# A change to a kernel

A Trainium2 kernel in raw Bass. Each change is traced through the code before it is run; then its result is given, and at the end why.

## The inputs

From the reference program:

~~~python
D_MODEL = 1024
BATCH = 1
SEQ = 256
DEPTH = 1
POOL_WINDOWS = (2, 4, 8, 16)
POOL_GROUPS = 4
POOL_GROUP_DIM = 128
POOL_WIDTH = POOL_GROUPS * POOL_GROUP_DIM
SB_HEADS = 8
SB_HEAD_DIM = 64
SB_WIDTH = SB_HEADS * SB_HEAD_DIM
Q_BLOCK = 128
IN_COLS = POOL_WIDTH + 3 * SB_WIDTH + 2 * D_MODEL
N_EXPERTS = 32
TOP_K = 4
D_EXPERT = D_MODEL
SWIGLU_LIMIT = 7.0
SWIGLU_ALPHA = 1.702
EXPERT_BLOCK = 256
EPS = 1e-6
kernel_name = "hybrid_pool_stickbreaking_moe_block"
_drawn_inputs = setup_inputs
def setup_inputs(seed: int = 0) -> dict:
    key = jax.random.key(seed)
    ks = jax.random.split(key, 20)
    f32 = jnp.float32
    nrm = lambda k, shape, fan_in: jax.random.normal(k, shape, f32) * (fan_in ** -0.5)
    L = DEPTH
    return {
        "x": jax.random.normal(ks[0], (BATCH, SEQ, D_MODEL), f32),
        "norm1_g": 1.0 + 0.05 * jax.random.normal(ks[1], (L, D_MODEL), f32),
        "w_in": nrm(ks[2], (L, D_MODEL, IN_COLS), D_MODEL),
        "q_norm_g": 1.0 + 0.05 * jax.random.normal(ks[3], (L, SB_HEAD_DIM), f32),
        "k_norm_g": 1.0 + 0.05 * jax.random.normal(ks[4], (L, SB_HEAD_DIM), f32),
        "w_pool_grp": nrm(ks[5], (L, POOL_GROUPS, POOL_GROUP_DIM, POOL_GROUP_DIM), POOL_GROUP_DIM),
        "pool_scale": 1.0 + 0.1 * jax.random.normal(ks[6], (L, POOL_WIDTH), f32),
        "w_pool_up": nrm(ks[7], (L, POOL_WIDTH, D_MODEL), POOL_WIDTH),
        "w_attn_up": nrm(ks[8], (L, SB_WIDTH, D_MODEL), SB_WIDTH),
        "w_out": nrm(ks[9], (L, D_MODEL, D_MODEL), D_MODEL),
        "norm2_g": 1.0 + 0.05 * jax.random.normal(ks[10], (L, D_MODEL), f32),
        "w_router": nrm(ks[11], (L, D_MODEL, N_EXPERTS), D_MODEL),
        "b_router": 0.01 * jax.random.normal(ks[12], (L, N_EXPERTS), f32),
        "w_gate_up": nrm(ks[13], (L, N_EXPERTS, D_MODEL, 2 * D_EXPERT), D_MODEL),
        "b_gate_up": 0.01 * jax.random.normal(ks[14], (L, N_EXPERTS, 2 * D_EXPERT), f32),
        "w_down": nrm(ks[15], (L, N_EXPERTS, D_EXPERT, D_MODEL), D_EXPERT),
        "b_down": 0.01 * jax.random.normal(ks[16], (L, N_EXPERTS, D_MODEL), f32),
    }
def setup_inputs(seed=0):
    import zlib
    import numpy as np
    out = dict(_drawn_inputs(seed))
    spreads = {}
    factors = {'b_router': 3.474, 'b_gate_up': 8.0, 'b_down': 8.0, 'q_norm_g': 3.04}
    for name, (base, spread) in spreads.items():
        noise = np.random.default_rng([zlib.crc32(name.encode()), seed]).standard_normal(out[name].shape)
        drawn = base * np.exp(spread * noise) if base else spread * noise
        out[name] = __import__('jax').numpy.asarray(drawn.astype(out[name].dtype))
    for name, factor in factors.items():
        out[name] = (out[name] * factor).astype(out[name].dtype)
    return out
~~~

## The kernel

This version passes the check below. Parts that the changes do not touch are left out, as marked.

~~~python
from contextlib import ExitStack
import concourse.bass as bass
from concourse import mybir
P = 128
ALU = mybir.AluOpType
ACT = mybir.ActivationFunctionType
F32 = mybir.dt.float32
F32R = mybir.dt.float32r
BF16 = mybir.dt.bfloat16
I32 = mybir.dt.int32
U32 = mybir.dt.uint32
AX_X = mybir.AxisListType.X
WINDOWS = (2, 4, 8, 16)
TOP_K = 4
LIMIT = 7.0
ALPHA = 1.702
EPS = 1e-6
FAR = 1000.0
TAKEN = 3.0e38
MASKED = -1.0e30
def hybrid_block_kernel(nc, x, norm1_g, w_in, q_norm_g, k_norm_g, w_pool_grp, pool_scale, w_pool_up,
                        w_attn_up, w_out, norm2_g, w_router, b_router, w_gate_up, b_gate_up, w_down,
                        b_down, out):
    D = x.shape[2]
    S = x.shape[1]
    T = S // P
    KD = D // P
    E = w_router.shape[2]
    HD = q_norm_g.shape[1]
    HEADS = w_attn_up.shape[1] // HD
    PAIRS = HEADS // 2
    G = len(WINDOWS)
    BLK = 512
    FH = D // 2
    SLOTS = 64
    MAX_OVER = S * TOP_K // SLOTS
    ITEMS = E + MAX_OVER
    COLS = ITEMS + 2
    NSLOT = 2 * KD
    NDOWN = KD // 2
    NGATE = KD // 2
    PAD = max(WINDOWS)
    EARLY = 5
# ... lines 44 to 47 left out
    with ExitStack() as ctx:
        def sb(name, shape, dt=F32):
            return ctx.enter_context(nc.sbuf_tensor(name, shape, dt))
        def sem(name):
            return ctx.enter_context(nc.semaphore(name))
        ring_at = (nc.sbuf_base + 31) // 32 * 32
        gate_ring = sb("gate_ring", [P, NSLOT, 2 * D])
# ... lines 55 to 75 left out
        item_table = sb("item_table", [1, COLS + 2], I32)
        def carve(area, lo, *dims, dt=F32):
            n = 1
            for d in dims:
# ... lines 80 to 89 left out
        NRAW, NHI, BW = 5, 2, KD * BLK
        HW = BW // 2
        HI_AT, PR_AT = 6, 5
        def buffer(name, at, dt):
            return nc.alloc_sbuf_tensor_at(name, [P, BW], dt, offset=ring_at + at * BW * 4)
        raw = [buffer(f"raw{j}", j, F32) for j in range(NRAW)]
# ... lines 96 to 120 left out
        UW = PAD + S
        uT = carve(area_m, 0, G, UW)
        rows = carve(area_m, 0, P)
        mid_up = carve(area_m, 0, 2 * D, dt=BF16)[0:E]
        qn = carve(area_m, 1088, T, BLK)
        kn = carve(area_m, 2176, T, BLK)
        sumA = carve(area_m, 1088, G, UW)
        sumB = carve(area_m, 2176, G, UW)
        gate_p = carve(area_m, 1088, KD, S)
        vn = carve(area_m, 3264, T, BLK)
        qT = carve(area_m, 4288, PAIRS, S)
        stage_up = carve(area_m, 3264, 2 * D)[0:E]
# ... lines 133 to 172 left out
        bank = [ctx.enter_context(nc.psum_tensor(f"bank{i}", [P, 512], F32)) for i in range(8)]
        acc, (glu_b, lin_b, y_b, t_b) = bank[0:4], bank[4:8]
        s_x = [sem(f"x_loaded{t}") for t in range(T)]
        s_small, s_rw = sem("small_loaded"), sem("gains_loaded")
        s_g1, s_cols2 = sem("first_gains_loaded"), sem("all_cols_ready")
        s_bias = sem("biases_loaded")
        BLOCKS = ["q", "k", "v", "u", "gp0", "gp1", "pool_up", "ga0", "ga1", "attn_up", "out0", "out1"]
        s_load = [[sem(f"raw{j}_half{h}_loaded") for h in range(2)] for j in range(NRAW)]
        s_hi, s_lo = sem("first_parts_done"), sem("rests_done")
        s_unit, s_ev, s_ga = sem("unit_done"), sem("unit_evacuated"), sem("attn_gate_ready")
# ... lines 183 to 191 left out
        s_rows, s_cols = sem("rows_transposed"), sem("cols_ready")
        s_proj, s_first = sem("projected"), sem("first_half_projected")
        s_qkn, s_vn, s_tr, s_qk = sem("qk_normed"), sem("v_ready"), sem("qk_transposed"), sem("qk_ready")
        s_dT = sem("pool_diff_ready")
# ... lines 196 to 198 left out
        s_oh, s_oT, s_mrg = sem("attnT_hi"), sem("attnT_ready"), sem("merged_ready")
        s_wo, s_x1 = sem("out_proj_done"), sem("x1_ready")
        s_hnT, s_hT2, s_hT3 = sem("x1_transposed"), sem("router_in_by_dve"), sem("router_in_by_act")
        s_back, s_sum = sem("x1_back_in_sum"), sem("moe_sum_done")
        s_swapped = sem("places_swapped")
# ... lines 204 to 230 left out
        NROWS = ROW_K + 1
        UNITS = [("u", 0), ("u", 1), ("gp0", 0), ("gp0", 1), ("mix", 0), ("mix", 1), ("gp1", 0), ("gp1", 1)] \
            + [("pool_up", j) for j in range(4)] + [("ga0", 0), ("ga0", 1), ("ga1", 0), ("ga1", 1)] \
            + [("attn_up", j) for j in range(4)]
        STEP = {0: 0, 1: 1, 2: 2, 3: 3, 6: 4, 7: 5}
        def used(b, h):
            if b == 0:
                return s_proj, 2
            if BLOCKS[b] == "k":
                return (s_first, 2) if h == 0 else (s_proj, 4)
            if BLOCKS[b] == "v":
                return s_proj, 6
            if BLOCKS[b] in ("out0", "out1"):
                return (s_first, b - 7) if h == 0 else (s_wo, 2 * b - 18)
            unit = UNITS.index((BLOCKS[b], 0))
            if BLOCKS[b] in ("pool_up", "attn_up"):
                return s_unit, unit + 2 * h + 2
            return s_unit, unit + h + 1
        BOTH, ONE, TWO = slice(0, 2), slice(0, 1), slice(1, 2)
        HI_OF = {0: (4, BOTH), 3: (5, ONE), 5: (5, TWO), 6: (6, BOTH), 8: (7, BOTH), 10: (8, ONE), 12: (8, TWO),
                 13: (9, ONE), 14: (9, TWO), 15: (10, ONE), 16: (10, TWO), 18: (11, ONE)}
        LO_OF = {0: (4, BOTH), 3: (5, ONE), 5: (5, TWO), 6: (6, BOTH), 9: (7, ONE), 10: (7, TWO), 11: (8, ONE),
                 13: (8, TWO), 14: (9, ONE), 15: (9, TWO), 17: (10, ONE)}
        FIRST_CHUNKS = [slice(0, 1), slice(1, 2)] + [slice(k, k + 2) for k in range(2, KD, 2)]
        def pieces(b):
            if b == 0:
                return [(ks.start * BLK, (ks.stop - ks.start) * BLK, i + 1) for i, ks in enumerate(FIRST_CHUNKS)]
            before = 1 + KD // 2 + 2 * (b - 1)
            return [(i * HW, HW, before + i + 1) for i in range(2)]
        def unit_wait(eng, n):
            eng.wait_ge(s_ev, n + 1)
        PROJ = (6, 2, 4)
        TR = (0, 6)
        def xT_of(k):
            return bank[5][:, 0:S] if k == 0 else bank[k // 2][:, (k % 2) * S:(k % 2 + 1) * S]
        def head_bank(h):
            return 2 * (h // 2 % 3) + h % 2
        SLOT = ((4, 5, 6, 7, 8, 9, 10, 11), (0, 1, 12, 13, 2, 3, 14, 15))
        IN_ROWS = [s // 2 for s in (8, 10) + SLOT[1][::2]]
        LOADS = [[1 + (c in IN_ROWS) for c in range(NSLOT // 2)],
                 [1 + (c in IN_ROWS or c in (SLOT[0][0] // 2, SLOT[0][2] // 2)) for c in range(NSLOT // 2)]]
        @block.sync
        def _(sp):
            for t in range(T):
                sp.dma_start(x_sb[:, t], x_t[:, t]).then_inc(s_x[t], 16)
            def load_block(b):
                n = BLOCKS[b]
                if n in col_of:
                    src = w_in_b[col_of[n]]
                elif n.startswith("out"):
                    src = w_out[0].rearrange("(k p) (b n) -> b p k n", p=P, n=BLK)[int(n[3])]
                else:
                    src = {"pool_up": w_pool_up, "attn_up": w_attn_up}[n][0].rearrange("(k p) n -> p k n", p=P)
                cn = src.shape[2] // 2
                for h in range(2):
                    if b >= NRAW:
                        sp.wait_ge(*used(b - NRAW, h))
                    sp.dma_start(raw[b % NRAW][:, h * HW:(h + 1) * HW].rearrange("p (k n) -> p k n", n=cn),
                                 src[:, :, h * cn:(h + 1) * cn]).then_inc(s_load[b % NRAW][h], 16)
            for c, ks in enumerate(FIRST_CHUNKS):
                sp.dma_start(raw[0][:, ks.start * BLK:ks.stop * BLK].rearrange("p (k n) -> p k n", n=BLK),
                             w_in_b[col_of["q"]][:, ks, :]).then_inc(s_block0[c], 16)
            sp.dma_start(grp_w, w_pool_grp[0].rearrange("g c d -> c g d")).then_inc(s_small, 16)
            for b in range(1, NRAW):
                load_block(b)
            sp.dma_start(router_w[:], w_router[0].rearrange("(k p) e -> p k e", p=P)).then_inc(s_small, 16)
            sp.dma_start(router_b[:], b_router[0:1, :].to_broadcast([P, E])).then_inc(s_small, 16)
            with nc.allow_non_contiguous_dma(reason="one gain per partition and chunk, 4 KB in all"):
                sp.dma_start(pair_gain[:].rearrange("p (c j) -> p c j", j=2),
                             norm2_g[0].rearrange("(c p j) -> p c j", p=P, j=2)).then_inc(s_g2, 16)
            for b in range(NRAW, len(BLOCKS)):
                if b == 10:
                    sp.wait_ge(s_o, HEADS)
                    sp.dma_start(stage_up, b_gate_up[0]).then_inc(s_bias, 16)
                    sp.dma_start(stage_down, b_down[0]).then_inc(s_bias, 16)
                load_block(b)
            def gate_to(half, c):
                s = SLOT[half][2 * c]
                return gate_ring[:, s:s + 2, :].rearrange("p j n -> p (j n)"), s_gl[s // 2]
            def load_gate(e, half, c):
                dst, done = gate_to(half, c)
                sp.dma_start(dst, w_gate_up[0, e, 2 * c * P:2 * (c + 1) * P, :].rearrange("(p j) n -> p (j n)", j=2)) \
                  .then_inc(done, 16)
            def load_gate_at(e, half, c):
                dst, done = gate_to(half, c)
                sp.dma_start(dst, w_gate_up[0, bass.ds(e, 1), 2 * c * P:2 * (c + 1) * P, :]
                             .rearrange("a (p j) n -> p (a j n)", j=2)).then_inc(done, 16)
            def down_to(c):
                return down_ring[:, c].rearrange("p j n -> p (j n)")
            def load_down(e, c):
                sp.dma_start(down_to(c), w_down[0, e, 2 * c * P:2 * (c + 1) * P, :]
                             .rearrange("(p j) n -> p (j n)", j=2)).then_inc(s_dl[c], 16)
            def down_src(e, c):
                return w_down[0, bass.ds(e, 1), 2 * c * P:2 * (c + 1) * P, :] \
                    .rearrange("a (p j) n -> p (a j n)", j=2)
            for c in range(NDOWN // 2):
                sp.dma_start(early_down[:, c].rearrange("p j n -> p (j n)"),
                             w_down[0, 1, 2 * c * P:2 * (c + 1) * P, :].rearrange("(p j) n -> p (j n)", j=2)) \
                  .then_inc(s_early, 16)
            def load_gate_rows(e, s, j):
                half = 0 if s in SLOT[0] else 1
                c = SLOT[half].index(s) // 2
                sp.dma_start(gate_ring[:, s, :],
                             w_gate_up[0, e, 2 * c * P:2 * (c + 1) * P, :].rearrange("(p j) n -> p j n", j=2)[:, j]) \
                  .then_inc(s_gl[s // 2], 16)
            sp.wait_ge(*used(7, 1))
            load_gate(0, 0, 0)
            sp.wait_ge(s_unit, UNITS.index(("pool_up", 3)) + 1)
            load_gate_rows(0, 10, 0)
            sp.wait_ge(*used(8, 1))
            load_gate(0, 0, 1)
            sp.wait_ge(*used(9, 0))
            load_gate_rows(0, 8, 0)
            sp.wait_ge(s_z, HEADS)
            load_down(0, 2)
            sp.wait_ge(s_bdown, 1)
            load_down(0, 3)
            sp.wait_ge(*used(9, 1))
            load_gate_rows(0, 9, 1)
            load_gate_rows(0, 11, 1)
            for b in (10, 11):
                for h in range(2):
                    sp.wait_ge(*used(b, h))
                    for s in SLOT[1][4 * (b - 10) + h:4 * (b - 10) + 4:2]:
                        load_gate_rows(1, s, h)
            sp.wait_ge(s_lg, T)
            load_down(0, 0)
            sp.wait_ge(s_parts, 2 * T)
            load_down(0, 1)
            for k in range(4):
                sp.wait_ge(s_gu, k + 1)
                load_gate_rows(2, SLOT[0][k], k % 2)
            for half in range(2):
                for c in range(NGATE):
                    if half == 0 and c < 2:
                        continue
                    sp.wait_ge(s_gu, half * KD + 2 * c + 2)
                    load_gate(2 + half, half, c)
            for c in range(NDOWN // 2, NDOWN):
                sp.wait_ge(s_du, c + 1)
                load_down(1, c)
            for c in range(NDOWN):
                sp.wait_ge(s_du, c + 1 if c < NDOWN // 2 else NDOWN + c + 1)
                load_down(2, c)
            with sp.Fori(2, EARLY) as i:
                for half in range(2):
                    for c in range(NGATE):
                        sp.wait_ge(s_gu, (i - 1) * (2 * KD) + (half * KD + 2 * c + 2))
                        load_gate_at(2 * i + half, half, c)
                    for c in range(NDOWN):
                        sp.wait_ge(s_du, (i - 1) * (2 * NDOWN) + (half * NDOWN + c + 1))
                        sp.dma_start(down_to(c), down_src(2 * i + half - 1, c)).then_inc(s_dl[c], 16)
            for c in range(NDOWN):
                sp.wait_ge(s_du, (2 * EARLY - 2) * NDOWN + c + 1)
                load_down(2 * EARLY - 1, c)
            sp.wait_ge(s_ids, 1)
            final = sp.value_load(item_table[0:1, COLS:COLS + 1], min_val=E // 2 - 1, max_val=ITEMS // 2 - 1)
            before = sp.value_load(item_table[0:1, COLS + 1:COLS + 2], min_val=E // 2 - 2, max_val=ITEMS // 2 - 2)
            def item(n):
                return sp.value_load(item_table[0:1, bass.ds(n, 1)], min_val=0, max_val=E - 1)
            def gate_of(e, previous, half):
                for c in range(NGATE):
                    sp.wait_ge(s_gu, previous * (2 * KD) + (half * KD + 2 * c + 2))
                    load_gate_at(e, half, c)
            def down_of(e, previous, half):
                for c in range(NDOWN):
                    sp.wait_ge(s_du, previous * (2 * NDOWN) + ((half + 1) * NDOWN + c + 1))
                    sp.dma_start(down_to(c), down_src(e, c)).then_inc(s_dl[c], 16)
# ... lines 399 to 414 left out
        def _(pool):
            order = [0]
            def link(ins):
                order[0] += 1
                ins.then_inc(s_pool, 1)
                pool.wait_ge(s_pool, order[0])
            consts = [0]
            def const(ins):
                consts[0] += 1
                ins.then_inc(s_const, 1)
                pool.wait_ge(s_const, consts[0])
            def select(view, compare, fill, mult=1, step=-1, base=0, n=P):
                return nc.gpsimd.affine_select(out=view, in_=view, compare_op=compare, fill=fill, base=base,
                                               pattern=[[step, n]], channel_multiplier=mult)
            def power(dst, src, n):
                return nc.gpsimd.tensor_tensor(dst, src, tiny[:, 6:7].to_broadcast([P, n]), ALU.pow)
            link(nc.gpsimd.memset(ident[:], 0.0))
            const(select(ident[:], ALU.not_equal, 1.0))
# ... lines 433 to 460 left out
            pool.wait_ge(s_rstd, 4)
            pool.wait_ge(s_wo, 2 * T)
            pool.wait_ge(s_bready, 1)
            const(nc.gpsimd.iota(o_j, pattern=[[1, MAX_OVER]], base=0, channel_multiplier=0,
# ... lines 465 to 471 left out
        N_CONST = 15
        @block.scalar
        def _(act):
            act.dma_start(rows[ROW_G1:ROW_G1 + KD, :], norm1_g[0].rearrange("(k p) -> k p", p=P)).then_inc(s_g1, 16)
            for r, src in ((ROW_G2, norm2_g), (ROW_PS, pool_scale)):
                n = src.shape[1] // P
                act.dma_start(rows[r:r + n, :], src[0].rearrange("(k p) -> k p", p=P)).then_inc(s_rw, 16)
            for r, src in ((ROW_Q, q_norm_g), (ROW_K, k_norm_g)):
                act.dma_start(rows[r:r + 1, :].rearrange("o (h d) -> o h d", d=HD),
                              src.unsqueeze(1).to_broadcast([1, 2, HD])).then_inc(s_rw, 16)
            act.wait_ge(s_const, 1)
            nc.scalar.activation(tiny[:, 10:11], ident[:, 0:1], ACT.Copy)
            def split(b, which=slice(0, None)):
                for lo, n, number in pieces(b)[which]:
                    h = lo // HW
                    if b >= NHI:
                        act.wait_ge(*used(b - NHI, h))
                    if b == 0:
                        act.wait_ge(s_block0[number - 1], 16)
                    else:
                        act.wait_ge(s_load[b % NRAW][h], 16 * ((b if b % NRAW else b - NRAW) // NRAW) + 16)
                    nc.scalar.activation(w_hi[b % NHI][:, lo:lo + n], raw[b % NRAW][:, lo:lo + n], ACT.Copy) \
                        .then_inc(s_hi, 1)
            for n in range(1 + KD // 2):
                if n >= 2:
                    split(0, slice(n, n + 1))
                for k in range(KD)[FIRST_CHUNKS[n]]:
                    if k == 0:
                        act.wait_ge(s_cols, 1)
                    if k < 2 or k % 2 == 0:
                        act.wait_ge(s_xT, k + 1 if k < 2 else k // 2 + 2)
                    nc.scalar.activation(act_in[:, 0, k, :], xT_of(k), ACT.Copy,
                                         scale=cols[:, ROW_G1 + k:ROW_G1 + k + 1]).then_inc(s_hTh, 1)
# ... lines 505 to 592 left out
            def rounded(t):
                for n in range(2):
                    nc.scalar.activation(parts[:, t, n * FH:(n + 1) * FH], x1[:, t, n * FH:(n + 1) * FH], ACT.Copy,
                                         scale=tiny[:, 4 + t:5 + t]).then_inc(s_p1, 1)
            def rounded_rest(t, n):
                act.wait_ge(s_rest, 2 * t + n + 1)
                nc.scalar.activation(parts[:, t, D + n * FH:D + (n + 1) * FH], rest[t][:, n * FH:(n + 1) * FH],
                                     ACT.Copy).then_inc(s_p1, 1)
            def x1_back(t):
                for n in range(2):
                    nc.scalar.activation(acc[2 * t + n][:], x1[:, t, n * FH:(n + 1) * FH], ACT.Copy).then_inc(s_back, 1)
            for t in range(T):
                act.wait_ge(s_x1, t + 1)
# ... lines 606 to 670 left out
            for t in range(T):
                act.wait_ge(s_sum, t + 1)
                nc.scalar.activation(out_sb[:, 2 * t + 1], acc[2 * t + 1][:], ACT.Copy).then_inc(s_outa, 1)
        @block.vector
        def _(dve):
            order = [0]
            def link(ins):
                order[0] += 1
                ins.then_inc(s_dve, 1)
                dve.wait_ge(s_dve, order[0])
            def tt(o, a, b, op):
                return nc.vector.tensor_tensor(o, a, b, op)
            def mean(n, view, width):
                nc.vector.tensor_scalar(view[0], view[1], 1.0 / width, EPS, ALU.mult, ALU.add).then_inc(s_mean, 1)
# ... lines 685 to 693 left out
            dve.wait_ge(s_cols, 1)
            def split(b, which=slice(0, None)):
                for lo, n, number in pieces(b)[which]:
                    dve.wait_ge(s_hi, number)
                    tt(w_lo[b % NRAW][:, lo:lo + n], raw[b % NRAW][:, lo:lo + n], w_hi_f[b % NHI][:, lo:lo + n],
                       ALU.subtract).then_inc(s_lo, 1)
            for n in range(1 + KD // 2):
                if n >= 2:
                    split(0, slice(n, n + 1))
                for k in range(KD)[FIRST_CHUNKS[n]]:
                    dve.wait_ge(s_hTh, k + 1 if k < 2 else k // 2 * 2 + 2)
                    nc.vector.scalar_tensor_tensor(out=act_in[:, 1, k, :], in0=xT_of(k),
                                                   scalar=cols[:, ROW_G1 + k:ROW_G1 + k + 1],
# ... lines 707 to 721 left out
            for n, dst in enumerate((qn, kn)):
# ... lines 723 to 731 left out
                if n == 0:
                    dve.wait_ge(s_spread, 1)
                    nc.vector.tensor_copy(cols[:, KD:NROWS], bank[1][:, S + KD:S + NROWS]).then_inc(s_cols2, 1)
                    nc.vector.tensor_scalar(rstd_rows, bank[1][:, 0:S], -1.0, None, ALU.mult).then_inc(s_spreadv, 1)
                    dve.wait_ge(s_cols2, 1)
                dve.wait_ge(s_rstd, 2 + n)
# ... lines 738 to 751 left out
            for b in range(2):
                nc.vector.tensor_scalar(kT[:, 2 * b:2 * b + 2, :], bank[TR[1] + b][:].rearrange("p (a n) -> p a n", n=S),
                                        cols[:, ROW_K:ROW_K + 1], None, ALU.mult).then_inc(s_qk, 1)
            split(3, TWO)
            dve.wait_ge(s_const, 4)
# ... lines 757 to 759 left out
            def bias_rest(count, stage, part):
                dve.wait_ge(s_cast, count)
                tt(stage, stage, part, ALU.subtract).then_inc(s_left, 1)
            def window_means():
                for g, w in enumerate(WINDOWS):
                    s = (sumA, sumB)[g % 2][:, g]
                    link(tt(s[:, 0:PAD], s[:, PAD:2 * PAD], inv_count[:, g, :], ALU.mult))
                    nc.vector.scalar_tensor_tensor(out=uT[:, g, 2 * PAD:], in0=s[:, 2 * PAD:], scalar=1.0 / w,
                                                   in1=uT[:, g, 2 * PAD:], op0=ALU.mult, op1=ALU.subtract)
                    link(tt(uT[:, g, PAD:2 * PAD], s[:, 0:PAD], uT[:, g, PAD:2 * PAD], ALU.subtract))
                nc.vector.memset(tiny[:, 7:8], 0.0).then_inc(s_dT, 1)
            def merged_rest(j):
                dve.wait_ge(s_mhi, j + 1)
                dve.wait_ge(s_mf, j + 1)
                tt(act_in[:, 1, 2 * j:2 * j + 2, :], gate_p[:, 2 * j:2 * j + 2, :],
                   carve(act_f[:, 0, :], 2 * j * S, 2, S), ALU.subtract).then_inc(s_mrg, 1)
# ... lines 776 to 856 left out
            def add_x(n, t):
                dve.wait_ge(s_wo, 2 * n + t + 1)
                return tt(x1[:, t, n * FH:(n + 1) * FH], acc[2 * t + n][:], x_sb[:, t, n * FH:(n + 1) * FH], ALU.add)
            def mean_square(t):
                dve.wait_ge(s_sumsq, 7 + t)
                mean(3 + t, (tiny[:, 2 + t:3 + t], tiny[:, t:t + 1]), D)
            def router_in(t):
                dve.wait_ge(s_hnT, t + 1)
                tt(hT[:, 0:KD // 2, t * P:(t + 1) * P], bank[4 + 2 * t][:].rearrange("p (a n) -> p a n", n=P),
                   cols[:, ROW_G2:ROW_G2 + KD // 2].unsqueeze(2).to_broadcast([P, KD // 2, P]), ALU.mult) \
                    .then_inc(s_hT2, 1)
            def remainder(t, n):
                dve.wait_ge(s_p1, 4 * t + n + 1)
                cut = slice(n * FH, (n + 1) * FH)
                nc.vector.scalar_tensor_tensor(out=rest[t][:, cut], in0=x1[:, t, cut], scalar=tiny[:, 4 + t:5 + t],
                                               in1=parts[:, t, cut], op0=ALU.mult, op1=ALU.subtract) \
                    .then_inc(s_rest, 1)
            def third_part(t, n):
                dve.wait_ge(s_p1, 4 * t + n + 3)
                tt(parts[:, t, 2 * D + n * FH:2 * D + (n + 1) * FH], rest[t][:, n * FH:(n + 1) * FH],
                   parts[:, t, D + n * FH:D + (n + 1) * FH], ALU.subtract).then_inc(s_parts, 1)
            def top(t):
                dve.wait_ge(s_lg, t + 1)
                dve.wait_ge(s_rstd, 4 + t)
                link(nc.vector.scalar_tensor_tensor(out=r_lg[:, t, 0:E], in0=bank[4 + 2 * t][:, 0:E],
                                                    scalar=tiny[:, 4 + t:5 + t], in1=router_b[:], op0=ALU.mult,
                                                    op1=ALU.add))
                link(nc.vector.max(r_top[:, t], r_lg[:, t, 0:E]))
                link(nc.vector.memset(r_top[:, t, TOP_K:], -TAKEN))
            def chosen(t):
                link(nc.vector.match_replace(out=r_left[:, t], in_to_replace=r_top[:, t], in_values=r_lg[:, t],
                                             imm_value=TAKEN))
                tt(r_sel[:, t], r_left[:, t, 0:E], r_lg[:, t, 0:E], ALU.not_equal).then_inc(s_sel, 1)
            def selector(half, col, signal):
                nc.vector.tensor_copy(sel_item[:, half, :], item_sel[:, col].to_broadcast([3 * E, SLOTS])) \
                    .then_inc(signal, 1)
# ... lines 893 to 922 left out
            def places(at):
                tt(place_bf.rearrange("p t (j s) -> p t j s", s=SLOTS),
                   iota64[:].unsqueeze(1).unsqueeze(1).to_broadcast([P, T, 2, SLOTS]),
                   pos_item[:, :, at].unsqueeze(3).to_broadcast([P, T, 2, SLOTS]), ALU.is_equal).then_inc(s_onehot, 1)
            def gated(at):
                tt(place_g.rearrange("p t (j s) -> p t j s", s=SLOTS),
                   place_bf.rearrange("p t (j s) -> p t j s", s=SLOTS),
                   gate_item[:, :, at].unsqueeze(3).to_broadcast([P, T, 2, SLOTS]), ALU.mult).then_inc(s_place, 1)
            def evacuate_gather(r, banks=(t_b, y_b)):
                src = banks[r][:].rearrange("p (a n) -> p a n", n=P)
                g = pair_gain[:, 4 * r:4 * r + 4].unsqueeze(2).to_broadcast([P, 4, P])
                tt(hT_items[:, 4 * r:4 * r + 4, :], src, g, ALU.mult).then_inc(s_gev, 1)
            for t, done in ((0, s_hot), (1, s_onehot)):
                tt(place_bf[:, t].rearrange("p (j s) -> p j s", s=SLOTS),
# ... lines 937 to 968 left out
            nc.vector.scalar_tensor_tensor(out=o_blk, in0=o_a, scalar=1.0, in1=o_sel[:, 0], op0=ALU.add,
                                           op1=ALU.mult)
            nc.vector.tensor_scalar(o_sel[:, 1], o_sel[:, 0], o_e[:, 0:1], None, ALU.mult)
            link(nc.vector.tensor_scalar(o_row[:, 0:1], y_b[0:1, 128:129], -1.0 / SLOTS, None, ALU.mult))
            link(nc.vector.tensor_scalar(o_row[:, 2:2 + MAX_OVER // 2],
                                         o_j[0:1, :].rearrange("p (a b) -> p b a", b=2)[:, 0, :],
                                         o_row[:, 0:1], None, ALU.is_lt))
            link(nc.vector.tensor_reduce(o_row[:, 1:2], o_row[:, 2:2 + MAX_OVER // 2], AX_X, ALU.add))
            for n in range(2):
# ... lines 978 to 983 left out
            def pair(i, span):
                for half in range(2):
                    n1 = 2 * i + (half + 1)
                    dve.wait_ge(s_gu, n1 * KD)
                    nc.vector.tensor_scalar(glu, glu_b[:], LIMIT, None, ALU.min).then_inc(s_glu, 1)
                    nc.vector.tensor_scalar(lin, lin_b[:], LIMIT, -LIMIT, ALU.min, ALU.max).then_inc(s_sr, 1)
                    dve.wait_ge(s_glu, n1)
# ... lines 991 to 1004 left out
                    if half == 0:
# ... lines 1006 to 1010 left out
                        gated(ahead)
                    else:
                        selector(0, span(2 * i + 2, 1), s_sela)
            dve.wait_ge(s_back, 2 * T)
            for half in range(2):
                n1 = half + 1
                dve.wait_ge(s_gu, n1 * KD)
                nc.vector.tensor_scalar(glu, glu_b[:], LIMIT, None, ALU.min).then_inc(s_glu, 1)
                nc.vector.tensor_scalar(lin, lin_b[:], LIMIT, -LIMIT, ALU.min, ALU.max).then_inc(s_sr, 1)
                dve.wait_ge(s_glu, n1)
# ... lines 1021 to 1026 left out
                if half == 0:
# ... lines 1028 to 1032 left out
                    row = y_b[0:1, 192:192 + MAX_OVER]
                    nc.vector.tensor_scalar(item_table[0:1, E:ITEMS], row, -1.0 / SLOTS, None, ALU.mult).then_inc(s_ids, 1)
                dve.wait_ge(s_aps, n1)
                nc.vector.tensor_copy((actT, actT_odd)[half], t_b[:].rearrange("p (a n) -> p a n", n=P)) \
                    .then_inc(s_actT, 1)
                if half == 0:
# ... lines 1039 to 1041 left out
                    gated(slice(2, 4))
                else:
                    selector(0, slice(2, 3), s_sela)
                    for n in range(2):
# ... lines 1046 to 1056 left out
            for half in range(2):
                n1 = 2 * final + (half + 1)
                dve.wait_ge(s_gu, n1 * KD)
                if half == 0:
                    selector(1, bass.ds(2 * final + 1, 1), s_selb)
                nc.vector.tensor_scalar(glu, glu_b[:], LIMIT, None, ALU.min).then_inc(s_glu, 1)
                nc.vector.tensor_scalar(lin, lin_b[:], LIMIT, -LIMIT, ALU.min, ALU.max).then_inc(s_sr, 1)
                dve.wait_ge(s_glu, n1)
# ... lines 1065 to 1073 left out
            for t in range(T):
                dve.wait_ge(s_sum, t + 1)
                nc.vector.tensor_copy(out_sb[:, 2 * t], acc[2 * t][:]).then_inc(s_outv, 1)
        @block.tensor
        def _(pe):
            def mm(o, lhsT, rhs, start):
                return nc.tensor.matmul(o, lhsT, rhs, start=start, stop=True, skip_group_check=True)
            def run_idle(to, count):
                for _ in range(count):
                    mm(to[:, 0:P], ident[:], ident[:], True)
            def run_beside(count):
                for _ in range(count):
                    mm(t_b[:, P:2 * P], ident[:], ident[:], False)
            pe.wait_ge(s_const, 1)
            run_idle(bank[7], 6)
            for t in range(T):
                pe.wait_ge(s_x[t], 16)
                for k in range(KD):
                    last = nc.tensor.transpose(xT_of(k)[:, t * P:(t + 1) * P], x_sb[:, t, k * P:(k + 1) * P], ident[:])
                    if t == T - 1 and (k == 0 or k % 2):
                        last.then_inc(s_xT, 1)
                if t == 0:
                    pe.wait_ge(s_g1, 16)
                    nc.tensor.transpose(bank[4][:, 0:KD], rows[0:KD], ident[0:KD, 0:KD]).then_inc(s_rows, 1)
            run_idle(bank[7], 3)
            def mm3(o, stat, mov, start):
                mm(o, stat[0], mov[0], start)
                mm(o, stat[0], mov[1], False)
                return mm(o, stat[1], mov[0], False)
            def weights(b, h, at, n):
                at = 2 * at + h * n if b == 0 else at + h * HW
                return w_hi[b % NHI][:, at:at + n], w_lo[b % NRAW][:, at:at + n]
            def acts(k, cols_at=0, n=S):
                return act_in[:, 0, k, cols_at:cols_at + n], act_in[:, 1, k, cols_at:cols_at + n]
            def wait_split(b, h):
                pe.wait_ge(s_lo, pieces(b)[h][2])
            HB = BLK // 2
            def project_first(banks):
                for k in range(KD):
                    pe.wait_ge(s_hT, k + 1)
                    if k < 2 or k % 2 == 0:
                        pe.wait_ge(s_lo, k + 1 if k < 2 else k // 2 + 2)
                    for t in range(T):
                        for h in range(2):
                            last = mm3(banks[t][:, h * HB:(h + 1) * HB], acts(k, t * P, P), weights(0, h, k * HB, HB),
                                       k == 0 and h == 0)
                            if k == KD - 1 and h == 0 and t == 0:
                                last.then_inc(s_first, 1)
                        if k == KD - 1:
                            last.then_inc(s_proj, 1)
            def project(b, banks, ready, done, between=None):
                for t, k in [(t, k) for k in range(KD) for t in range(T)]:
                    if t == 0:
                        ready(k)
                        if k == 0:
                            wait_split(b, 0)
                    last = mm3(banks[t][:, 0:HB], acts(k, t * P, P), weights(b, 0, k * HB, HB), k == 0)
                last.then_inc(s_first, 1)
                if between:
                    between()
                for t in range(T):
                    for k in range(KD):
                        if t == 0 and k == 0:
                            wait_split(b, 1)
                        last = mm3(banks[t][:, HB:BLK], acts(k, t * P, P), weights(b, 1, k * HB, HB), False)
                    last.then_inc(done, 1)
            def wide(o, b, t, after={}):
                o = o[:].rearrange("p (h n) -> p h n", h=2)
                hi = w_hi[b % NHI][:].rearrange("p (h x) -> p h x", h=2)
                lo = w_lo[b % NRAW][:].rearrange("p (h x) -> p h x", h=2)
                for k in range(KD):
                    if t == 0 and k == 0:
                        wait_split(b, 0)
                        wait_split(b, 1)
                    last = mm3(o, acts(k, t * P, P), (hi[:, :, k * HB:(k + 1) * HB], lo[:, :, k * HB:(k + 1) * HB]),
                               k == 0)
                    if k in after:
                        after[k]()
                return last
            def no_wait(k):
                pass
            def merged_there(k):
                if k % 2 == 0:
                    pe.wait_ge(s_mrg, k // 2 + 1)
            def transposed(src, b, count):
                pe.wait_ge(s_qkn, count)
                for a in range(PAIRS):
                    for t in range(T):
                        last = nc.tensor.transpose(
                            bank[b + a // 2][:, (a % 2) * S + t * P:(a % 2) * S + (t + 1) * P],
                            src[:, t, a * P:(a + 1) * P], ident[:])
                last.then_inc(s_tr, 1)
            project_first(bank[PROJ[0]:PROJ[0] + T])
            def spread():
                pe.wait_ge(s_diag, 1)
                pe.wait_ge(s_const, 5)
                pe.wait_ge(s_rw, 16 * 4)
                mm(bank[1][:, 0:S], minus, rstd_diag, True)
                nc.tensor.transpose(bank[1][:, S:S + NROWS], rows[0:NROWS], ident[0:NROWS, 0:NROWS]) \
                    .then_inc(s_spread, 1)
            project(1, bank[PROJ[1]:PROJ[1] + T], no_wait, s_proj, spread)
            pe.wait_ge(s_spreadv, 1)
            transposed(qn, TR[0], T)
            wide(bank[PROJ[2]], 2, 0).then_inc(s_proj, 1)
            wide(bank[PROJ[2] + 1], 2, 1, {2: lambda: transposed(kn, TR[1], 2 * T)}).then_inc(s_proj, 1)
            pe.wait_ge(s_const, 7)
            pe.wait_ge(s_qk, 4)
            for n, (name, j) in enumerate(UNITS):
                t = STEP.get(n, -1)
                if t == 2:
                    pe.wait_ge(s_vn, T)
                if 0 <= t - 2 < PAIRS:
                    pe.wait_ge(s_prob, 2 * (t - 2) + 2)
# ... lines 1187 to 1215 left out
                for half in range(2):
                    dst = o[:, half * S:(half + 1) * S]
                    if name == "mix":
                        if n == 4 and half == 0:
                            pe.wait_ge(s_dT, 1)
                            pe.wait_ge(s_small, 16 * 3)
                        last = mm(dst, grp_w[:, 2 * j + half, :], uT[:, 2 * j + half, PAD:], half == 0)
                        continue
                    b = BLOCKS.index(name)
                    if name in ("pool_up", "attn_up"):
                        which = name == "attn_up"
                        if j == 0 and half == 0:
                            pe.wait_ge(s_oT, HEADS) if which else unit_wait(pe, 5)
                        if j % 2 == 0 and half == 0:
                            wait_split(b, j // 2)
                        for k in range(G):
                            last = mm3(dst, weights(b, j // 2, k * FH + (j % 2 * 2 + half) * P, P),
                                       (mix_in[:, int(which), 0, k, :], mix_in[:, int(which), 1, k, :]),
                                       half == 0 and k == 0)
                        continue
                    if half == 0:
                        wait_split(b, j)
                    for k in range(KD):
                        last = mm3(dst, weights(b, j, k * HB + half * P, P), acts(k), half == 0 and k == 0)
                last.then_inc(s_unit, 1)
            def x1_transposed(t):
                pe.wait_ge(s_x1, t + 1)
                for k in range(KD):
                    last = nc.tensor.transpose(bank[4 + 2 * t + k // 4][:, (k % 4) * P:(k % 4 + 1) * P],
                                               x1[:, t, k * P:(k + 1) * P], ident[:])
                last.then_inc(s_hnT, 1)
            def router(t, ks):
                for k in ks:
                    if k == 0:
                        pe.wait_ge(s_hT2, t + 1)
                    if k >= KD // 2:
                        pe.wait_ge(s_hT3, t * (KD // 2) + k - KD // 2 + 1)
                    last = mm(bank[4 + 2 * t][:, 0:E], hT[:, k, t * P:(t + 1) * P], router_w[:, k, :], k == 0)
                if k == KD - 1:
                    last.then_inc(s_lg, 1)
            project(BLOCKS.index("out0"), [acc[0], acc[2]], merged_there, s_wo)
            b = BLOCKS.index("out1")
            wide(acc[1], b, 0).then_inc(s_wo, 1)
            for h in range(2):
                for k in range(KD):
                    last = mm3(acc[3][:, h * HB:(h + 1) * HB], acts(k, P, P), weights(b, h, k * HB, HB),
                               h == 0 and k == 0)
                if h == 0:
                    last.then_inc(s_first, 1)
                    x1_transposed(0)
            last.then_inc(s_wo, 1)
            router(0, range(0, KD // 2))
            x1_transposed(1)
            router(0, range(KD // 2, KD))
            router(1, range(KD))
            pe.wait_ge(s_sel, 1)
            mm(t_b[:, 0:E], below_bf[:], r_sel[:, 0], True)
            mm(t_b[:, E:2 * E], ones_bf[:], r_sel[:, 0], False)
            def bias(to, half, table, at):
                for c in range(2):
                    mm(to[c * SLOTS:(c + 1) * SLOTS, :], sel_item[:, half, :], table[:, at + c * FH:at + (c + 1) * FH],
                       True)
            pe.wait_ge(s_bready, 1)
            pe.wait_ge(s_sela, 1)
            pe.wait_ge(s_sr, 1)
            bias(glu_b, 0, bias_up, 0)
            bias(lin_b, 0, bias_up, D)
            run_beside(2)
            pe.wait_ge(s_sel, T)
            mm(t_b[:, E:2 * E], below_bf[:], r_sel[:, 1], False).then_inc(s_cnt, 1)
            def gather(r, ready=None, banks=(t_b, y_b)):
                o = banks[r]
                first = True
                for t in range(T):
                    for part in range(3):
                        if ready:
                            ready(r, t, part)
                        for k in range(4 * r, 4 * r + 4):
                            lo = part * D + k // 2 * 2 * P
                            last = mm(o[:, (k % 4) * P:(k % 4 + 1) * P],
                                      parts[:, t, lo + k % 2:lo + 2 * P:2], place_bf[:, t, :], first)
                            first = False
                last.then_inc(s_gps, 1)
            def part_there(r, t, part):
                if part == 0:
                    if r == 0:
                        pe.wait_ge((s_hot, s_onehot)[t], 1)
                    pe.wait_ge(s_p1, 4 * t + r + 1)
                elif part == 1:
                    pe.wait_ge(s_p1, 4 * t + r + 3)
                else:
                    pe.wait_ge(s_parts, 2 * t + r + 1)
            run_idle(y_b, 3)
            gather(0, part_there)
            gather(1, part_there)
            def by_expert():
                pe.wait_ge(s_gev, 1)
                pe.wait_ge(s_gates, 1)
                for t in range(T):
                    nc.tensor.transpose(t_b[0:E, t * P:(t + 1) * P], pos_item[:, t, 0:E], ident[:])
                    last = nc.tensor.transpose(t_b[0:E, (T + t) * P:(T + t + 1) * P], gate_item[:, t, 0:E], ident[:])
                last.then_inc(s_tab, 1)
            def expert_counts():
                pe.wait_ge(s_gev, 2)
                for t in range(T):
                    last = mm(y_b[0:E, 0:MAX_OVER], r_sel[:, t], ones_bf[:, 0:MAX_OVER], t == 0)
                last.then_inc(s_tab, 1)
            def blocks_before():
                pe.wait_ge(s_tabv, 1)
                mm(y_b[0:1, 128:129], o_neg[:, 0:1], o_cnt[:, 0:1], False)
                mm(y_b[0:E, 64:64 + MAX_OVER], below_bf[0:E, 0:E], o_cbf, False).then_inc(s_tab, 1)
            def over_items():
                pe.wait_ge(s_tabv, 2)
                pe.wait_ge(s_oTT, 1)
                for t in range(T):
                    v = y_b[:, 256 + t * MAX_OVER:256 + (t + 1) * MAX_OVER]
                    mm(v, o_T[:, t, :], o_sel[:, 0], t == 0)
                    mm(v, o_neg, o_blk, False)
                    mm(y_b[:, 256 + (T + t) * MAX_OVER:256 + (T + t + 1) * MAX_OVER], o_T[:, T + t, :], o_sel[:, 0],
                       False)
                mm(y_b[0:1, 192:192 + MAX_OVER], o_neg[:, 0:1], o_sel[:, 1], False).then_inc(s_tab, 1)
            def combine():
                for t in range(T):
                    for n in range(2):
                        yield mm(acc[2 * t + n][:], place_T[:, t, :], y_pair[:, n * FH:(n + 1) * FH], False)
            def gate_up(i, half, ks, after={}, first=False):
                for k in ks:
                    s = SLOT[half][k]
                    if half == 0 and k % 4 == 0:
                        pe.wait_ge(s_gev, 2 * i + (k // 4 + 1))
                    if k % 2 == 0:
                        if first:
                            pe.wait_ge(s_gl[s // 2], 16 * LOADS[0][s // 2])
                        else:
                            pe.wait_ge(s_gl[s // 2], 16 * i + 16 * LOADS[1][s // 2])
                    for b, m in ((glu_b, 0), (lin_b, 1)):
                        for c in range(2):
                            lo = m * D + c * FH
                            last = mm(b[c * SLOTS:(c + 1) * SLOTS, :], hT_items[:, k, half * SLOTS:(half + 1) * SLOTS],
                                      gate_ring[:, s, lo:lo + FH], False)
                    last.then_inc(s_gu, 1)
                    if k in after:
                        after[k]()
            def act_transposed(n1):
                pe.wait_ge(s_actr, n1)
                for c in range(FH // P):
                    lo = c // 2 * 2 * P
                    last = nc.tensor.transpose(t_b[:, c * P:(c + 1) * P], lin[:, lo + c % 2:lo + 2 * P:2], ident[:])
                last.then_inc(s_aps, 1)
            def down(to, src, weight, ks):
                for k in ks:
                    f0 = (k // 4) * SLOTS
                    w = weight(k)
                    for c in range(2):
                        last = mm(to[c * SLOTS:(c + 1) * SLOTS, :], src[:, k % 4, f0:f0 + SLOTS],
                                  w[:, k // 2, k % 2, c * FH:(c + 1) * FH], False)
                    if k % 2:
                        last.then_inc(s_du, 1)
            def pair(i):
                for half in range(2):
                    n0 = 2 * i + half
                    slots = slice(half * SLOTS, (half + 1) * SLOTS)
                    if half == 0:
                        pe.wait_ge(s_sela, i + 1)
                    else:
                        pe.wait_ge(s_selb, i + 1)
                    pe.wait_ge(s_sr, n0 + 1)
                    for c in range(2):
                        for b, m in ((glu_b, 0), (lin_b, 1)):
                            lo = m * D + c * FH
                            mm(b[c * SLOTS:(c + 1) * SLOTS, :], sel_item[:, half, :], bias_up[:, lo:lo + FH], True)
                    for k in range(KD):
                        s = SLOT[half][k]
                        if half == 0 and k % 4 == 0:
                            pe.wait_ge(s_gev, 2 * i + k // 4 + 1)
                        if k % 2 == 0:
                            pe.wait_ge(s_gl[s // 2], 16 * i + 16 * LOADS[1][s // 2])
                        for b, m in ((glu_b, 0), (lin_b, 1)):
                            for c in range(2):
                                lo = m * D + c * FH
                                last = mm(b[c * SLOTS:(c + 1) * SLOTS, :], hT_items[:, k, slots],
                                          gate_ring[:, s, lo:lo + FH], False)
                        last.then_inc(s_gu, 1)
                    if half == 0:
# ... lines 1400 to 1406 left out
                        last.then_inc(s_ptp, 1)
                    else:
                        pe.wait_ge(s_place, i + 2)
                        gather(0)
# ... lines 1411 to 1414 left out
                    for c in range(FH // P):
                        lo = c // 2 * 2 * P
                        last = nc.tensor.transpose(t_b[:, c * P:(c + 1) * P], lin[:, lo + c % 2:lo + 2 * P:2], ident[:])
                    last.then_inc(s_aps, 1)
                    if half == 0:
                        pe.wait_ge(s_pt, i + 1)
                    else:
                        pe.wait_ge(s_gev, 2 * i + 4)
                    for c in range(2):
# ... lines 1424 to 1426 left out
                    for k in range(KD):
                        if k % 2 == 0:
                            pe.wait_ge(s_dl[k // 2], 32 * i + 16 * (half + (0 if k < NDOWN else 1)))
                        f0 = (k // 4) * SLOTS
                        for c in range(2):
# ... lines 1432 to 1435 left out
            def first_even(k):
                if k % 2 == 0:
                    pe.wait_ge(s_dl[k // 2], 16)
                return down_ring
            def first_odd(k):
                if k == 0:
                    pe.wait_ge(s_early, 16 * (NDOWN // 2))
                if k >= NDOWN and k % 2 == 0:
                    pe.wait_ge(s_dl[k // 2], 32)
                return early_down if k < NDOWN else down_ring
# ... lines 1446 to 1480 left out
            def combine_one(half, y, t):
                places = (place_T, place_S) if half == 0 else (place_S, place_T)
                for n in range(2):
                    slots = slice(n * SLOTS, (n + 1) * SLOTS)
                    last = mm(acc[2 * t + n][:], places[n][slots, t, :], y[slots, :], False)
                return last
            def last_down(half):
                def weight(k):
                    if k % 2 == 0:
                        pe.wait_ge(s_dl[k // 2], 32 * final + 16 * (half + (0 if k < NDOWN else 1)))
                    return down_ring
                return weight
# ... lines 1493 to 1533 left out
_INS = ["x", "norm1_g", "w_in", "q_norm_g", "k_norm_g", "w_pool_grp", "pool_scale", "w_pool_up", "w_attn_up",
        "w_out", "norm2_g", "w_router", "b_router", "w_gate_up", "b_gate_up", "w_down", "b_down"]
def kernel(**inputs):
# ... lines 1537 to 1542 left out
    for name in _INS:
        a = _np.ascontiguousarray(inputs[name])
        arrays[f"in_{name}_dram"] = a
        args.append(nc.dram_tensor(f"in_{name}_dram", a.shape, _mybir.dt.from_np(a.dtype),
                                   kind="ExternalInput").ap())
    out = nc.dram_tensor("out_0_dram", inputs["x"].shape, _mybir.dt.float32, kind="ExternalOutput").ap()
# ... lines 1549 to 1552 left out
~~~

## The check

Each version is built for the chip and then run in the instruction-level simulator with its race detector on. The run must end, and the outputs must be finite and agree with the reference within bounds. A version can fail by a data race, a semaphore race, a deadlock, NaN or inf, wrong values, a read of memory that it has not written, or a refusal by the build. The simulator fills memory that was never written with NaN and refuses most reads of bytes that still belong to an earlier tile. The race detector takes semaphore waits and drains, with what follows from them, as order. Queue order serves between TensorE's matmuls and transposes, except in the row-tile case below; on another engine it does not order a compute instruction's write after an earlier compute instruction's read, whatever the distance. It also counts as data races, when nothing orders them, two engines on one PSUM bank and 32-partition quadrant, reads included; two matmuls from different row tiles of one tiling mode into one bank and quadrant; and two Pool instructions in which different Q7 cores both read or both write the same 16 partitions, the cores being counted from each operand's start partition. A wait on an engine's compute instruction covers its earlier compute instructions. Most reads of SBUF or PSUM bytes last written under another tensor's name are refused, padding included.

## Change 1, to the kernel above

~~~diff
--- before.py
+++ after.py
@@ -285,6 +285,10 @@
                 for h in range(2):
                     if b >= NRAW:
                         sp.wait_ge(*used(b - NRAW, h))
+                    if n == "out1":
+                        sp.dma_start(raw[b % NRAW][:, h * HW:(h + 1) * HW].rearrange("p (k n) -> p k n", n=BLK),
+                                     src[:, h * KD // 2:(h + 1) * KD // 2, :]).then_inc(s_load[b % NRAW][h], 16)
+                        continue
                     sp.dma_start(raw[b % NRAW][:, h * HW:(h + 1) * HW].rearrange("p (k n) -> p k n", n=cn),
                                  src[:, :, h * cn:(h + 1) * cn]).then_inc(s_load[b % NRAW][h], 16)
             for c, ks in enumerate(FIRST_CHUNKS):
@@ -1137,16 +1141,23 @@
                             wait_split(b, 1)
                         last = mm3(banks[t][:, HB:BLK], acts(k, t * P, P), weights(b, 1, k * HB, HB), False)
                     last.then_inc(done, 1)
-            def wide(o, b, t, after={}):
-                o = o[:].rearrange("p (h n) -> p h n", h=2)
+            def wide(o, b, t, after={}, halfway=None):
+                by_chunk = BLOCKS[b] == "out1"
+                o = o[:] if by_chunk else o[:].rearrange("p (h n) -> p h n", h=2)
                 hi = w_hi[b % NHI][:].rearrange("p (h x) -> p h x", h=2)
                 lo = w_lo[b % NRAW][:].rearrange("p (h x) -> p h x", h=2)
                 for k in range(KD):
                     if t == 0 and k == 0:
                         wait_split(b, 0)
+                    if t == 0 and k == (KD // 2 if by_chunk else 0):
                         wait_split(b, 1)
-                    last = mm3(o, acts(k, t * P, P), (hi[:, :, k * HB:(k + 1) * HB], lo[:, :, k * HB:(k + 1) * HB]),
-                               k == 0)
+                    if by_chunk:
+                        w = [a[:, k // (KD // 2), k % (KD // 2) * BLK:(k % (KD // 2) + 1) * BLK] for a in (hi, lo)]
+                    else:
+                        w = [a[:, :, k * HB:(k + 1) * HB] for a in (hi, lo)]
+                    last = mm3(o, acts(k, t * P, P), w, k == 0)
+                    if halfway and k == KD // 2 - 1:
+                        last.then_inc(halfway, 1)
                     if k in after:
                         after[k]()
                 return last
@@ -1256,14 +1267,7 @@
             project(BLOCKS.index("out0"), [acc[0], acc[2]], merged_there, s_wo)
             b = BLOCKS.index("out1")
             wide(acc[1], b, 0).then_inc(s_wo, 1)
-            for h in range(2):
-                for k in range(KD):
-                    last = mm3(acc[3][:, h * HB:(h + 1) * HB], acts(k, P, P), weights(b, h, k * HB, HB),
-                               h == 0 and k == 0)
-                if h == 0:
-                    last.then_inc(s_first, 1)
-                    x1_transposed(0)
-            last.then_inc(s_wo, 1)
+            wide(acc[3], b, 1, {KD // 2 - 1: lambda: x1_transposed(0)}, s_first).then_inc(s_wo, 1)
             router(0, range(0, KD // 2))
             x1_transposed(1)
             router(0, range(KD // 2, KD))
~~~

### Trace

1. Diff inventory.
   - `load_block`: for "out1" (b = 11), each half-load takes four k chunks by 512 columns in place of eight by 256. It touches `raw[1]` and `s_load[1][h]`.
   - `wide`: new argument `halfway`, flag `by_chunk`, a flat `o`, `wait_split(b, 1)` moved to k = 4 for out1, new operand slices, and an increment after k = 3.
   - Call site: the two-half loop into `acc[3]` (bank 3) becomes a `wide` call with `x1_transposed(0)` after k = 3, `s_first` as `halfway`, and `s_wo` at the end.

2. Load shapes. KD = 8, BLK = 512, BW = 4096, HW = 2048. The destination is `raw[1][:, h*2048:(h+1)*2048]`, which with n = 512 gives [128, 4, 512]. The source is `src[:, h * KD // 2:(h + 1) * KD // 2, :]`: 0:4 for h = 0 and 4:8 for h = 1, also [128, 4, 512]. `src` is the `[1]` item of the "b p k n" view, so columns 512 to 1023 of w_out. `continue` skips the old load, so each half gets one increment of 16. Blocks 1, 6 and 11 give 48 per half. ACT's `split(11)` waits for 16 * (11 // 5) + 16 = 48. The counts match.

3. Reuse of `raw[1]`. Before each half the queue waits for `used(6, h)`: `s_unit` at unit + 2 or unit + 4 of pool_up. The bytes written for half h are the same range as before the change. That guard frees the same range, so this closes.

4. Is the split still valid under the new layout? `pieces(11)` gives (0, 2048, 26) and (2048, 2048, 27), since before = 1 + 4 + 20 = 25. The ACT copy and the DVE subtract go element by element over those ranges, so `w_hi[1]` and `w_lo[1]` inherit the chunk-major order. Half h holds chunks 4h to 4h+3, with 512 columns each.

5. Operand slices in `wide`. `hi` and `lo` are [128, 2, 2048]. k = 0 takes [:, 0, 0:512]; k = 3 takes [:, 0, 1536:2048]; k = 4 takes [:, 1, 0:512]; k = 7 takes [:, 1, 1536:2048]. The stationary operand is `acts(k, t*128, 128)`, the same chunk k. The moving operand has 512 columns and the output is [128, 512] fp32: exactly one bank, within the limit. `mm3` indexes `mov[0]` and `mov[1]`, and `w` is a list of two. Element order into the bank is now plain columns 0 to 511, the same placement as halves of 256 laid side by side.

6. Does another block fall into the new path? The other printed call to `wide` has b = 2, "v", so `by_chunk` is false. There `o` is rearranged, both waits fall at k = 0 and `w` is built as before. Block 10 goes through `project`, with its column-half load unchanged. Does any other printed reader of block 11 use the old layout? The removed loop with `weights(b, h, k * HB, HB)` was one; both remaining calls are `wide`. Consistent.

7. Waits for t = 0. k = 0 waits for `s_lo` ≥ 26, and k = 0..3 read only half 0. k = 4 waits for `s_lo` ≥ 27 before its first read of half 1. The 27th increment may come while PE reads half 0, but the bytes of halves 0 and 1 are disjoint in both `w_hi[1]` and `w_lo[1]`. The t = 1 call needs no wait, as PE already passed both. The DVE and ACT lines for (11, TWO) are left out; formerly PE waited for 27 even earlier, so the moved wait cannot create a cycle with them.

8. Starting `acc[1]` before 27 drops an implied order: could some engine still read bank 1? Printed uses are `spread` and attention, where `head_bank(7)` = 2 * (3 % 3) + 1 = 1. attn_up units wait for `s_oT` ≥ HEADS, and out0 waits at k = 6 for `s_mrg` ≥ 4, which depends on those units' results. Attention's evacuations are thus upstream of out0. `add_x(1, 0)` reads bank 1 only after `s_wo` ≥ 3, which marks the end of this group. The unit banks lie in omitted lines; nothing printed reads bank 1 between increments 26 and 27.

9. PSUM accumulation for `acc[3]`. k = 0 has start true over all 512 columns, and the later matmuls accumulate. Between k = 3 and k = 4, `x1_transposed(0)` writes banks 4 and 5. The Trainium skill's PSUM page confines a `first_mm` clear to the bank that is written, so the open group in bank 3 keeps its bits. PE issues the rest in order.

10. Can that interruption deadlock? `x1_transposed(0)` waits for `s_x1` ≥ 1. Its inputs are `add_x(0, 0)` (`s_wo` ≥ 1) and `add_x(1, 0)` (`s_wo` ≥ 3). `s_wo` is 2 after out0 and 3 after the `acc[1]` call, both before this point. The old code stopped at the same values, `s_wo` = 3 and `s_first` = 4, so nothing new is demanded of DVE.

11. `s_first` count. `project_first` gives 1, k 2, out0 3, and the halfway increment 4. `used(11, 0)` waits for (s_first, 4) and `used(11, 1)` for (s_wo, 4). The increment sits on the last matmul of k = 3; the `s_wo` increment sits on the last of k = 7, another instruction.

12. Are the bytes free when `s_first` reaches 4? The gate loads for b = 11, h = 0 take `SLOT[1][4:8:2]` = slots 2 and 14; h = 1 takes 3 and 15. A slot is 2 * 1024 * 4 = 8192 bytes and a raw half is 2048 * 4 = 8192 bytes. Slot 2 is the first half of `raw[1]`; with HI_AT = 6, slot 14 is the first half of the second hi buffer if those buffers use the same spacing (their lines are left out). After k = 3 of t = 1, only half 1 is read. All t = 0 reads came earlier in PE order. Under the old column layout this release would have been too early for chunks 4 to 7, but the load changed with it. Half 1 goes only after `s_wo` = 4, when k = 7 is done.

13. Do `act_in` readers move past a release? Before, the second column half read all eight chunks of `act_in` after `s_first` = 4; now only chunks 4 to 7 are read there. The late reads are a subset, still ended by `s_wo` = 4, which `add_x(1, 1)` takes before reading bank 3.

14. Weighing. The four places that must agree (load, split, slices, releases) all do. The riskiest access is the reload of slots 2 and 14 at `s_first` = 4; it is closed by `last.then_inc(halfway, 1)` at k == KD // 2 - 1 together with the index `k // (KD // 2)`, which keeps later reads in half 1. The leftover risk is in omitted lines around bank 1 and the last split. The forecast is a pass.

Verdict before the run: it passes the check (chance of passing: 93 in 100).

### Result

The version passed the check. It also gave the right result on a Trainium2 chip.

## Why change 1 passed

A near version failed with a data race:

~~~text
RaceCondition: Single-core race (core 0)
WRITE(gate_ring) without proper synchronization with prior op READ(w_lo1_55) which is PE instruction #1174, but this WRITE is only synchronized with PE instructions through #1164. The current op is SDMA packets on HWDGE queue of SP (qSPDynamicHW) engines 0,1,2,3,4,5,6,7,8,9,10,11,12,13,14,15 (#49 on engine 0).
Prior Instruction I-3025 :  PE Matmult out=[dt.float32@bank3_set:[[512, 128], [1, 512]]] in=[dt.float32r@w_lo1_55_set+1024:[[4096, 128], [2048, 2], [1, 256]], dt.float32r@act_in_62_set+1152:[[4096, 128], [1, 128]]] start_tensor_calc=False stop_tensor_calc=True tile_size=(128, 128) tile_position=(0, 0) 
[cut]
~~~

From that version to this one:

~~~diff
--- before.py
+++ after.py
@@ -286,4 +286,8 @@
                     if b >= NRAW:
                         sp.wait_ge(*used(b - NRAW, h))
+                    if n == "out1":
+                        sp.dma_start(raw[b % NRAW][:, h * HW:(h + 1) * HW].rearrange("p (k n) -> p k n", n=BLK),
+                                     src[:, h * KD // 2:(h + 1) * KD // 2, :]).then_inc(s_load[b % NRAW][h], 16)
+                        continue
                     sp.dma_start(raw[b % NRAW][:, h * HW:(h + 1) * HW].rearrange("p (k n) -> p k n", n=cn),
                                  src[:, :, h * cn:(h + 1) * cn]).then_inc(s_load[b % NRAW][h], 16)
@@ -349,12 +353,9 @@
             load_gate_rows(0, 9, 1)
             load_gate_rows(0, 11, 1)
-            for h in range(2):
-                sp.wait_ge(*used(10, h))
-                for s in SLOT[1][h:4:2]:
-                    load_gate_rows(1, s, h)
-            for m in range(2):
-                sp.wait_ge(*used(11, m))
-                for j in range(2):
-                    load_gate_rows(1, SLOT[1][4 + 2 * m + j], j)
+            for b in (10, 11):
+                for h in range(2):
+                    sp.wait_ge(*used(b, h))
+                    for s in SLOT[1][4 * (b - 10) + h:4 * (b - 10) + 4:2]:
+                        load_gate_rows(1, s, h)
             sp.wait_ge(s_lg, T)
             load_down(0, 0)
@@ -1142,5 +1143,6 @@
                     last.then_inc(done, 1)
             def wide(o, b, t, after={}, halfway=None):
-                o = o[:].rearrange("p (h n) -> p h n", h=2)
+                by_chunk = BLOCKS[b] == "out1"
+                o = o[:] if by_chunk else o[:].rearrange("p (h n) -> p h n", h=2)
                 hi = w_hi[b % NHI][:].rearrange("p (h x) -> p h x", h=2)
                 lo = w_lo[b % NRAW][:].rearrange("p (h x) -> p h x", h=2)
@@ -1148,7 +1150,11 @@
                     if t == 0 and k == 0:
                         wait_split(b, 0)
+                    if t == 0 and k == (KD // 2 if by_chunk else 0):
                         wait_split(b, 1)
-                    last = mm3(o, acts(k, t * P, P), (hi[:, :, k * HB:(k + 1) * HB], lo[:, :, k * HB:(k + 1) * HB]),
-                               k == 0)
+                    if by_chunk:
+                        w = [a[:, k // (KD // 2), k % (KD // 2) * BLK:(k % (KD // 2) + 1) * BLK] for a in (hi, lo)]
+                    else:
+                        w = [a[:, :, k * HB:(k + 1) * HB] for a in (hi, lo)]
+                    last = mm3(o, acts(k, t * P, P), w, k == 0)
                     if halfway and k == KD // 2 - 1:
                         last.then_inc(halfway, 1)
~~~

The most fragile point is `last.then_inc(halfway, 1)` after k = 3 of the `acc[3]` group. It brings `s_first` to 4, and the SP queue then overwrites `SLOT[1][4:8:2]`, slots 2 and 14, the first halves of `raw[1]` and, by address arithmetic, likely of `w_hi[1]`. The release is sound because `load_block` puts chunks 0 to 3 of "out1" in half 0, and `wide` reads chunks 4 to 7 with `k // (KD // 2)` equal to 1. Slots 3 and 15 wait for `s_wo` = 4.

The near version kept the column-half layout with the same early increment. Its release loop also loaded `SLOT[1][4]` and `SLOT[1][5]`, slots 2 and 3, at `used(11, 0)`. The message prints a `w_lo1_55` read at +1024 with `[2048, 2], [1, 256]`. That is k = 4 touching both halves; `act_in` +1152 is k = 4, t = 1. The write was ordered only through PE #1164. Eight transposes and one matmul fit between that and #1174, so #1164 is likely the last k = 3 matmul.

The deciding rule comes from the check and the message: a DMA overwrite needs a wait that covers every earlier PE read of the same bytes. Chunk-major halves plus release by half supply it. The near version's effect on a chip was not run.

The trace in hindsight. The forecast was right. Step 12 decided it, with the slices of step 5 and the load of step 2. It named the old layout's danger for chunks 4 to 7, which is the k = 4 read in the message. Step 6 is false in one count: "The other printed call to `wide` has b = 2"; two printed calls have b = 2, and both take the old path, so its conclusion stands. Step 8 is false where it says of bank 1 "Printed uses are `spread` and attention": `xT_of(2)` and `xT_of(3)`, the transposes of `qn` into banks 0 and 1, and `x1_back(0)` use it too. The first two come long before out1 and the last writes x1 back after it, so its conclusion stands. Step 12 rested on left-out lines for the hi buffers, and steps 7 and 8 on left-out lines for the last split and unit banks. The simulator pass settles that no race or deadlock was found there. The message shows that `w_lo1_55` overlaps `gate_ring`, which the printed lines left unseen.

To carry over. When a semaphore increment moves to the middle of a matmul group and frees half of a weight buffer, check that every later k reads only the other half, and that the load layout, the operand slices and the list of reloaded slots use the same division.
